# A change to a kernel

A Trainium2 kernel in raw Bass. Each change is traced through the code before it is run; then its result is given, and at the end why.

## The inputs

From the reference program:

~~~python
D_MODEL = 1024
BATCH = 1
SEQ = 512
DEPTH = 1
DEC_BATCH = 1
DEC_SEQ = 64
PAST_LEN = 256
CHUNK = 64
Q_BLOCK = 128
N_MEM = 256
FOX_HEADS = 8
FOX_HEAD_DIM = 64
FOX_WIDTH = FOX_HEADS * FOX_HEAD_DIM
MLA_HEADS = 8
MLA_NOPE_DIM = 64
MLA_ROPE_DIM = 32
MLA_V_DIM = 64
MLA_WIDTH = MLA_HEADS * MLA_V_DIM
MLA_Q_RANK = 384
MLA_KV_RANK = 256
MIX_WIDTH = FOX_WIDTH + MLA_WIDTH
MEM_HEADS = 4
MEM_HEAD_DIM = 128
MEM_WIDTH = MEM_HEADS * MEM_HEAD_DIM
D_FF = -(-8 * D_MODEL // (3 * 256)) * 256
ROPE_THETA = 10000.0
RMS_EPS = 1e-6
FORGET_BIAS_INIT = 3.0
FOX_SCALE = FOX_HEAD_DIM ** -0.5
MLA_SCALE = (MLA_NOPE_DIM + MLA_ROPE_DIM) ** -0.5
MEM_SCALE = MEM_HEAD_DIM ** -0.5
IN_SPLITS = (FOX_WIDTH, FOX_WIDTH, FOX_WIDTH, FOX_HEADS, MLA_Q_RANK, MLA_KV_RANK, MLA_ROPE_DIM)
IN_WIDTH = 3 * FOX_WIDTH + FOX_HEADS + MLA_Q_RANK + MLA_KV_RANK + MLA_ROPE_DIM
kernel_name = "hybrid_fox_mla_streaming_step"
~~~

The reference program's inputs, by name, type and shape:

~~~text
x_prompt: float32 [1, 512, 1024]
x_sample: float32 [1, 64, 1024]
mem_prompt: float32 [1, 256, 1024]
cache_fox_k: float32 [1, 1, 256, 8, 64]
cache_fox_v: float32 [1, 1, 256, 8, 64]
cache_fox_logf: float32 [1, 1, 256, 8]
cache_mla_ckv: float32 [1, 1, 256, 256]
cache_mla_kr: float32 [1, 1, 256, 32]
cache_mem_k: float32 [1, 1, 256, 4, 128]
cache_mem_v: float32 [1, 1, 256, 4, 128]
g_mix: float32 [1, 1024]
w_in: float32 [1, 1024, 2216]
b_f: float32 [1, 8]
g_cq: float32 [1, 384]
w_uq: float32 [1, 384, 768]
g_ckv: float32 [1, 256]
w_ukv: float32 [1, 256, 1024]
g_fox_out: float32 [1, 512]
g_mla_out: float32 [1, 512]
w_o: float32 [1, 1024, 1024]
g_mem_src: float32 [1, 1024]
w_mk: float32 [1, 1024, 512]
w_mv: float32 [1, 1024, 512]
g_mem: float32 [1, 1024]
w_mq: float32 [1, 1024, 512]
w_mo: float32 [1, 512, 1024]
g_ffn: float32 [1, 1024]
w_gate: float32 [1, 1024, 2816]
w_up: float32 [1, 1024, 2816]
w_down: float32 [1, 2816, 1024]
g_final: float32 [1024]
~~~

## The kernel

This version passes the check below. Parts that the changes do not touch are left out, as marked.

~~~python
from contextlib import ExitStack
import numpy as np
import concourse.bass as bass
from concourse import mybir
F32 = mybir.dt.float32
F32R = mybir.dt.float32r
BF16 = mybir.dt.bfloat16
ALU = mybir.AluOpType
ACT = mybir.ActivationFunctionType
AX = mybir.AxisListType.X
D = 1024
TP, TS = 512, 64
T = TP + TS
HT = T // 2
PAST = 256
NK = TP + PAST + TS
# ... lines 17 to 19 left out
NM, MH, MD = 256, 4, 128
FF = 2816
KT = D // 128
FT = FF // 128
TT = 5
# ... lines 25 to 28 left out
EPS = 1e-6
# ... lines 30 to 66 left out
G_MIX, G_CQ, G_CKV, G_OUT, G_MEM, G_FFN, G_FIN, G_SRC, G_BF = 0, 8, 11, 13, 21, 29, 37, 45, 53
C_GAIN, C_ID, C_TABQ, C_TABK, C_MASK = 0, 64, 192, 192 + T, 192 + 2 * T
C_END = C_MASK + 64 + 512 + 512
S_EPS, S_RCM, S_RC2, S_T10, S_F10, S_NMAX, S_SUM, S_RI, S_COL, S_RCC, S_MCOL, S_MRC = (
    0, 1, 6, 11, 21, 31, 36, (56, 80), 66, 71, 76, 78)
S_LSD, S_LRC = S_SUM, S_SUM + 10
LAST_W, LAST_N = 96, 3
LAST_S = (0, 3)
def tok(tt):
    return 128 if tt < 4 else TS
def build(nc, i_, o_, cum_dram):
    end = nc.sbuf_usable_end
    base = (nc.sbuf_base + 63) // 64 * 64
    def place(name, shape, dt, at):
        size = int(np.prod(shape[1:])) * (2 if dt == BF16 else 4)
        assert at + size <= end, (name, at, size, end)
        return nc.alloc_sbuf_tensor_at(name, list(shape), dt, offset=at), at + (size + 31) // 32 * 32
# ... lines 84 to 86 left out
    ident, c = place("ident", [128, 128], F32, c)
    gains, c = place("gains", [128, 64], F32, c)
    small, c = place("small", [128, 96], F32, c)
    ones, c = place("ones", [128, 8], F32, c)
    rstd, c = place("rstd", [128, T], F32, c)
    sqbase = c
    sqacc, c = place("sqacc", [128, TT * 128], F32, c)
# ... lines 94 to 96 left out
    hhi, c = place("hhi", [128, KT, T], F32R, c)
    lobase = c
    hlo, c = place("hlo", [128, KT, T], F32R, c)
# ... lines 100 to 106 left out
    evt, _ = place("evt", [128, T], F32, fbase)
    tabk, _ = place("tabk", [128, T], F32, c)
    rb, c = place("rb", [128, TT, 2, 64], F32, c)
    krf, c2 = place("krf", [128, NK], F32, c)
    osum, _ = place("osum", [64, T], F32, c)
    lfk, _ = place("lfk", [8, NK], F32, c)
    assert c2 <= fbase + 2 * WB * 4
    whi3, c2 = place("whi3", [128, WB], F32R, fbase)
    wlo3, c2 = place("wlo3", [128, WB], F32R, c2)
    xs, _ = place("xs", [128, KT, T], F32, xbase)
    vst, _ = place("vst", [128, 7, 512], F32, xbase)
    pt0, c2 = place("pt0", [128, 13 * 128 + 192], F32, xbase)
    pt1, c2 = place("pt1", [128, 13 * 128 + 192], F32, c2)
    assert c2 <= xbase + 14848
    pt = (pt0, pt1)
    probs, c2 = place("probs", [128, 1664], F32, xbase + 14848)
    assert c2 <= xbase + 21504
    xb, _ = place("xb", [128, KT, T], F32, xbase)
    mpt0, c2 = place("mpt0", [128, 1152], F32, xbase)
    mprobs, c2 = place("mprobs", [128, 5, 256], F32, c2)
    mpt1, c2 = place("mpt1", [128, 1152], F32, c2)
    mpt = (mpt0, mpt1)
    olof, _ = place("olof", [128, 8, T], F32, lobase)
    ncum, _ = place("ncum", [8, NK], F32, xbase + 14336)
# ... lines 131 to 133 left out
        t, c2 = place(f"q1{p}", [128, T], F32R, c)
        q1.append(t)
        t, _ = place(f"q2{p}", [128, T], F32R, c2)
        q2.append(t)
        t, c2 = place(f"qf{p}", [128, T], F32, c2)
        qf.append(t)
        t, c2 = place(f"k1{p}", [128, NK], F32R, c2)
# ... lines 141 to 145 left out
    fo, _ = place("fo", [128, 4, T], F32, vbase)
    maskf, c2 = place("maskf", [128, 64 + 512], F32, vbase + 9216)
    maskm, c2 = place("maskm", [128, 512], F32, c2)
    assert c2 <= vbase + 14336
    va, _ = place("va", [128, 2, 7, 4, 64], F32, vbase + 14336)
# ... lines 151 to 155 left out
    ckvlo, _ = place("ckvlo", [128, 2, NK], F32R, c)
    ckvf, c = place("ckvf", [128, 2, NK], F32, c)
    assert c <= rbase + 2 * FT * T * 4
    sq2, c2 = place("sq2", [128, TT * 128], F32, rbase + 3 * rsize + 2 * T * 4)
    bias, _ = place("bias", [8, 3, NK], F32R, rbase + 2 * rsize)
    qt, _ = place("qt", [128, T], F32, sqbase)
    kt, _ = place("kt", [128, NK], F32, tmpbase)
    xa, _ = place("xa", [128, KT, T], F32, cbase)
    memh, c2 = place("memh", [128, KT, NM], F32R, rbase)
    rmem, c2 = place("rmem", [128, NM], F32, c2)
    assert c2 <= rbase + rsize
    meml, _ = place("meml", [128, KT, NM], F32R, vbase)
    memf, _ = place("memf", [128, KT, NM], F32, vbase)
    msq, _ = place("msq", [128, KT, NM], F32, rbase + rsize)
    kmh, c2 = place("kmh", [128, MH, 512], F32R, rbase + rsize)
    kml, _ = place("kml", [128, MH, 512], F32R, c2)
    kmf, c2 = place("kmf", [128, MH, 512], F32, c2)
    vmf, c2 = place("vmf", [128, 4, 512], F32, c2 + 8192)
    assert c2 <= vbase
    mohi, c2 = place("mohi", [128, MH, T], F32R, vbase)
    mqh, c2 = place("mqh", [128, MH, T], F32R, vbase + 10240)
    mql, _ = place("mql", [128, MH, T], F32R, c2)
    mqf, c2 = place("mqf", [128, MH, T], F32, c2)
    assert c2 <= cbase
    molo, _ = place("molo", [128, MH, T], F32R, rbase)
    c2 = rbase + MH * T * 4
    assert c2 <= rbase + rsize
    hidf, c = place("hidf", [128, FT, T], F32, rbase)
    hidlo, _ = place("hidlo", [128, FT, T], F32R, rbase)
    hf, c2 = place("hf", [128, KT, T], F32, rbase + 4 * T * 4)
    tf, c2 = place("tf", [128, 4, 4, HT], F32, c2)
    assert c2 <= c
    th, tl = [], []
    for t in range(3):
        a, c = place(f"th{t}", [128, 4, HT], F32R, c)
        th.append(a)
        if t == 0:
            th0f, _ = place("th0f", [128, 4, HT], F32, c - 4 * HT * 4)
        if t == 1:
            th1f, _ = place("th1f", [128, 4, HT], F32, c - 4 * HT * 4)
            tl1f, _ = place("tl1f", [128, 4, HT], F32, c)
        if t == 2:
            tl2f, _ = place("tl2f", [128, 4, HT], F32, c)
        a, c = place(f"tl{t}", [128, 4, HT], F32R, c)
        tl.append(a)
    wraw2, c = place("wraw2", [128, 2, WB], F32, c)
# ... lines 202 to 210 stand in the diff
    s6, c2 = place("s6", [128, WB // 2], F32, xbase + KT * T * 4)
    assert c2 <= fbase
    hhif, _ = place("hhif", [128, KT, T], F32, hbase)
    with ExitStack() as ctx:
        ps = ctx.enter_context(nc.psum_tensor("ps", [128, 8, 512], F32))
        flat = ps[:, :, :].rearrange("p a b -> p (a b)")
        def sem(name):
            return ctx.enter_context(nc.semaphore(name))
# ... lines 219 to 226 left out
        def need(eng, s, value, i=0, per=0):
# ... lines 228 to 238 left out
        g_hi, g_lo, g_used = sem("g_hi"), sem("g_lo"), sem("g_used")
# ... lines 240 to 245 left out
        n_col, n_sd, n_rc, n_row, n_rs, s_rc2 = (sem("n_col"), sem("n_sd"), sem("n_rc"), sem("n_row"), sem("n_rs"),
                                                 sem("s_rc2"))
        r_x, r_sq, r_acc, r_hi, r_lo = sem("r_x"), sem("r_sq"), sem("r_acc"), sem("r_hi"), sem("r_lo")
# ... lines 249 to 277 left out
        s_gr, s_hf, s_silu = sem("s_gr"), sem("s_hf"), sem("s_silu")
# ... lines 279 to 285 stand in the diff
        h_lopool = s_kvacc, 1
        h_lovec = s_kr, 4
        h_hi = s_fe, 2
        e_sq = s_kvhi, 2
        e_acc = s_frc, 1
        def after(eng, counted, value):
            eng.wait_ge(counted[0], counted[1] + value)
# ... lines 293 to 315 left out
        x_low = slice(0, HT)
        x_high = slice(HT, T)
# ... lines 318 to 323 left out
        NW = FT - 2
        G = NW - 1
        V_LOW6, V_S4, V_C11, V_S2, V_S6, V_S3, V_C22, V_LOW2, V_LOW4, V_LOW3 = 1, 2, 3, 4, 5, 6, 7, 8, 9, 10
# ... lines 327 to 333 stand in the diff
        HI_AT = {0: 5, 1: 6, 2: 7, 4: 8, 3: 9, 5: 10, 6: 11}
        p_a21, p_s4, p_s2, p_s3 = ps[:, 7, :], ps[:, 6, :], ps[:, 5, :], ps[:, 4, :]
        ND = 4 * len(DOWN_K)
        D_KN = [k // 2 for k in DOWN_K]
# ... lines 338 to 344 stand in the diff
            D_VEC += [(s, "low6")] if s else []
            D_VEC += [(s + 1, "s4"), (s, "x3"), (s + 1, "s2"), (s + 1, "s6"), (s + 1, "s3"), (s, "x2"), (s, "x5"),
                      (s, "x4"), (s + 1, "low2"), (s + 1, "x1"), (s + 1, "low4"), (s + 1, "low3"), (s, "x6")]
        D_VEC += [(LA - 1, "x7"), (LA, "low6"), (LB, "s4"), (LA, "x3"), (LB, "s2"), (LB, "s6"), (LB, "s3"), (LB, "low2"), (LB, "x1"),
                  (LA, "x2"), (LA, "x4"), (LB, "low4"), (LB, "x3"), (LB, "low3"), (LA, "x6"), (LB, "low6"), (LB, "x2"), (LB, "x4"),
# ... lines 350 to 359 stand in the diff
                return 5 + 7 * (NW + LA) + ENDING.index((s, j)) + 1
            return U_AT[j] + 7 * (NW + s)
        def ff_used(p, j):
            return U_AT[j] + 7 * p
        def vec_at(s, name):
            return D_VEC.index((s, name)) + 1
        def hi_at(s, j):
            if (s, j) in END_HI:
# ... lines 368 to 394 stand in the diff
                   {0: used_at(3, 4), 2: used_at(3, 3), 1: used_at(3, 5), 4: used_at(3, 6), 3: used_at(3, 0), 5: used_at(3, 1),
                    6: used_at(3, 3)}]
# ... lines 397 to 420 left out
        def turns_made(eng, c, count):
            after(eng, h_turn, 4 * c + count)
        def reach(eng, s, base, per, p):
            p0, i = p
            if i is None:
                eng.wait_ge(s, base + per * p0)
            else:
                eng.wait_ge(s, i * (2 * per) + (base + per * p0))
        def back(p, n=1):
            return p[0] - n, p[1]
# ... lines 431 to 438 stand in the diff
# ... lines 439 to 504 left out
        def _(pe):
# ... lines 506 to 963 left out
            for c in range(4):
# ... lines 965 to 968 left out
                for k in range(KT):
# ... lines 970 to 977 left out
                    for half in range(2):
                        cc = slice(half * HT, half * HT + HT)
# ... lines 980 to 986 left out
            def summed(out, j, w, x, kn):
# ... lines 988 to 992 left out
                mm.then_inc(g_used, 1)
            def bank_of(j, e):
                return {0: e, 2: e, 3: e, 5: e, 1: 2, 4: 3, 6: 3}[j]
            def part(p, j):
                low_done(pe, j, p)
                if only(p, 0) and j in W_T:
                    pe.wait_ge(r_lo, W_T[j])
                if j == 0:
# ... lines 1001 to 1007 stand in the diff
                    if only(p, 0):
                        pe.wait_ge(s_hf, 1)
                    else:
# ... lines 1011 to 1017 stand in the diff
                    reach(pe, w_copy, 4, 4, p)
                else:
                    reach(pe, w_vec, V_0 + V_C22, V_N, p)
# ... lines 1021 to 1027 stand in the diff
                else:
                    down(0, 0)
                for j in (5, 6):
                    part(q, j)
            def down(s, j, bank=None):
# ... lines 1033 to 1037 left out
                else:
                    after(pe, d_vec, vec_at(s, f"low{j}"))
                if s % 4 == 0:
# ... lines 1041 to 1047 stand in the diff
                    if s:
                        after(pe, d_vec, vec_at(s - 1, "x2"))
                    else:
                        pe.wait_ge(w_vec, V_0 + V_N * G + V_C11)
                elif j == 4 and s < LB:
# ... lines 1053 to 1059 stand in the diff
                    after(pe, d_vec, vec_at(s, "x5"))
# ... lines 1061 to 1065 left out
                if bank is None:
                    bank = bank_of(j, s % 2)
# ... lines 1068 to 1075 left out
            for s in range(LA):
                for j in (2, 1, 4, 3):
                    down(s, j)
                down(s + 1, 0)
# ... lines 1080 to 1088 stand in the diff
                                              start=n0 == 0 and n == 0, stop=n0 == 2, skip_group_check=True)
                mm.then_inc(n_col, 1)
            def last_rows(half):
                pe.wait_ge(n_rc, 6 + half)
                for n in range(LAST_N):
                    at = S_LRC + LAST_S[half] + n
                    mm = nc.tensor.transpose(ps[:, 5 * half, LAST_W * n:LAST_W * n + LAST_W],
                                             small[0:LAST_W, at:at + 1].to_broadcast([LAST_W, 128]), ident[0:LAST_W, 0:LAST_W])
                mm.then_inc(n_row, 1)
            LAST_BANK = {(LA, 6): 7, (LB, 4): 4, (LB, 6): 6}
            for s, j in ENDING:
                if (s, j) == (LB, 6):
                    last_columns(0)
# ... lines 1102 to 1106 left out
        def _(act):
            copy = ACT.Copy
            def activation(out, src, func=copy, **kw):
                return nc.scalar.activation(out, src, func, **kw)
# ... lines 1111 to 1409 left out
            def op_high(j, p):
                raw = w_raw(p)
                if only(p, 0):
                    act.wait_ge(g_used, (1, 1, 2, 2, 3, 3, 4)[j])
                else:
                    ff_done(act, j, back(p))
                if j in (0, 1, 5):
                    act.wait_ge(w_load[p[0] % 2], 32 * (p[0] // 2 + 1)) if p[1] is None else \
                        act.wait_ge(w_load[p[0] % 2], p[1] * 32 + 32 * (p[0] // 2 + 1))
                    src = raw[:, 1, 512:1024] if j == 5 else raw[:, 0, 512 * j:512 * j + 512]
                else:
                    sums_done(act, {4: 2, 2: 6, 3: 3, 6: 6}[j], p)
                    src = weight_sum(j, p)
                activation(w_operand(0, j), src).then_inc(g_hi, 1)
# ... lines 1424 to 1433 left out
            def first_copy(p):
                ff_done(act, 0, p)
                if not only(p, 0):
                    reach(act, w_vec, V_0 - V_N + V_C11, V_N, p)
                activation(pp[0], ps[:, p[0] % 2, 0:HT]).then_inc(w_copy, 1)
# ... lines 1439 to 1448 stand in the diff
                activation(tmp2[:, 0, :], tmp2[:, 0, :], ACT.Silu).then_inc(s_silu, 1)
            first = (0, None)
# ... lines 1451 to 1457 left out
            op_high(4, first)
# ... lines 1459 to 1483 stand in the diff
                op_high(2, p)
                op_high(4, p)
                chain_copy(2, q)
                op_high(3, p)
                if last:
                    hidden_high(0, 4)
                    hidden_high(0, 3)
                    down_a21(1)
# ... lines 1492 to 1499 stand in the diff
# ... lines 1500 to 1505 left out
            def down_high(s, j):
                if s < LB or j not in (4, 6):
                    act.wait_ge(g_used, used_at(s - 1, j))
                else:
                    act.wait_ge(g_used, used_at(7, 5))
                if j in (0, 1, 5):
                    down_loaded(act, s)
                    src = down_raw(s, *((0, 0) if j == 0 else (0, 1) if j == 1 else (1, 1)))
                else:
                    after(act, d_vec, vec_at(s, {4: "s2", 2: "s6", 3: "s3", 6: "s6"}[j]))
                    src = down_sum(s, j)
                activation(down_operand(s, 0, j), src).then_inc(g_hi, 1)
            def pair_squares(b):
                after(act, d_vec, vec_at(8 + b, "x7"))
# ... lines 1520 to 1529 stand in the diff
                    window((1 + e, i))
# ... lines 1531 to 1539 stand in the diff
                    gate_silu((G, None))
# ... lines 1541 to 1544 left out
                for j in (0, 1, 2, 4, 3, 5):
                    if j == 5:
                        down_a21(s + 2)
                    down_high(s + 1, j)
# ... lines 1549 to 1579 stand in the diff
            def gain(g, j):
                return gains[:, g + j:g + j + 1]
# ... lines 1582 to 1586 left out
            v.memset(small[:, S_EPS:S_EPS + 1], EPS).then_inc(s_init, 1)
            def add_square(j):
                dve.wait_ge(s_sq, j + 1)
                need(dve, s_acc, j - 1)
                v.tensor_tensor(sqacc[:, 0:T], sqacc[:, 0:T], tmp2[:, j % 2, :], ALU.add).then_inc(s_acc, 1)
# ... lines 1592 to 1982 left out
            def t_sum(n, a, b):
                dve.wait_ge(x_hf, KT)
# ... lines 1985 to 1987 left out
            def t_rest(n):
                dve.wait_ge(r_hi, 16 + n + 1)
                v.tensor_tensor(t_lo[n], tf[:, T_OF[n] - 1, :, :], f(t_hi[n]), ALU.subtract).then_inc(r_lo, 1)
            gt, ut = tmp2[:, 0, :], tmp2[:, 1, :]
            def early_gate(t):
                dve.wait_ge(g_used, 2 * t + 1)
                v.tensor_tensor(halves(gt), two(2 * t), halves(rstd[:, :]), ALU.mult).then_inc(s_gr, 1)
# ... lines 1995 to 2000 stand in the diff
# ... lines 2001 to 2010 left out
                v.tensor_tensor(weight_sum(4, p), a21, a22, ALU.add).then_inc(w_vec, 1)
# ... lines 2012 to 2023 left out
            first = (0, None)
# ... lines 2025 to 2032 left out
            dve.wait_ge(n_rs, 5)
# ... lines 2034 to 2041 left out
# ... lines 2042 to 2067 stand in the diff
            def window(q):
                p = back(q, -1)
                if not only(q, 0):
                    gate_high(back(q))
                op_rest(6, q)
                weight_sum_4(p)
                if not only(q, 0):
                    hidden(back(q))
                gate_low(q)
                weight_sums(p)
                up_high(q)
# ... lines 2079 to 2093 stand in the diff
                if s > 1:
# ... lines 2095 to 2097 left out
                v.tensor_tensor(down_sum(s, 4), ps[:, 7, 0:down_w(s)], down_raw(s, 1, 1), ALU.add).then_inc(d_vec[0], 1)
# ... lines 2099 to 2105 left out
            def down_low(s, j):
                dve.wait_ge(g_hi, hi_at(s, j))
# ... lines 2108 to 2115 stand in the diff
                v.tensor_tensor(xb[:, m, cols], ps[:, bank, 0:HT], xb[:, m, cols], ALU.add).then_inc(d_vec[0], 1)
            def x1(s):
                added(s, 0, s % 2, 0, x_low)
            def x2(s):
# ... lines 2120 to 2124 left out
            def x5(s):
                added(s, 4, 3 if s < LB else 4, 1, x_high, "x4" if s >= LA else None)
            def x6(s):
                added(s, 5, s % 2, 1, x_low)
            def x7(s):
# ... lines 2130 to 2134 left out
            for s in range(LA):
# ... lines 2136 to 2150 left out
                down_low(s + 1, 4)
# ... lines 2152 to 2158 stand in the diff
            x3(LA)
# ... lines 2160 to 2177 left out
            def reciprocals(half):
                dve.wait_ge(n_sd, 6 + half)
# ... lines 2180 to 2205 stand in the diff
            def rest(b):
# ... lines 2207 to 2338 left out
            pool.wait_ge(r_lo, 16)
# ... lines 2340 to 2342 left out
            def op_low(j, p):
                raw = w_raw(p)
# ... lines 2345 to 2371 stand in the diff
                    a, b = src[6], quarter(hidf, c, 0, x_high)
                elif j == 2:
                    turns_made(pool, c, 1)
                    a, b = src[6], src[4]
                else:
                    turns_made(pool, c, 3)
                    a, b = src[1], src[2]
                if j in T_PLACE[c]:
                    pool.wait_ge(g_used, T_PLACE[c][j])
                g.tensor_tensor(src[j], a, b, ALU.subtract).then_inc(h_turn[0], 1)
            def hidden_low(c, j):
# ... lines 2383 to 2437 stand in the diff
                need(sp, f_lo, b - 1)
# ... lines 2439 to 2565 left out
            def down_load(s):
                at = 2 * sum(down_w(n) * 2 for n in range(s))
                w = 2 * down_w(s)
                for r in range(2):
                    sp.dma_start(w_raw((NW + s, None))[:, r, 0:w], i_["w_down"][:, at + w * r:at + w * r + w])\
                        .then_inc(w_load[(NW + s) % 2], 16)
# ... lines 2572 to 2575 left out
            for n in range(2, NW + ND):
# ... lines 2577 to 2579 left out
# ... lines 2580 to 2590 stand in the diff
                sp.wait_ge(s_kst[p], 16)
# ... lines 2592 to 2598 stand in the diff
# ... lines 2599 to 2602 left out
    half = RD // 2
# ... lines 2604 to 2607 left out
    both = np.concatenate([cos, cos, -sin, sin], 1).T
# ... lines 2609 to 2622 left out
    first = np.concatenate([krf, cq[:, 0:256]], 1)
# ... lines 2624 to 2671 left out
    for at, gain in ((G_MIX, g_mix), (G_CQ, g_cq), (G_CKV, g_ckv), (G_OUT, g_fox_out), (G_OUT + 4, g_mla_out), (G_MEM, g_mem),
                     (G_FFN, g_ffn), (G_FIN, g_final), (G_SRC, g_mem_src)):
# ... lines 2674 to 2711 left out
~~~

## The check

Each version is built for the chip and then run in the instruction-level simulator with its race detector on. The run must end, and the outputs must be finite and agree with the reference within bounds. A version can fail by a data race, a semaphore race, a deadlock, NaN or inf, wrong values, a read of memory that it has not written, or a refusal by the build. The simulator fills memory that was never written with NaN and refuses most reads of bytes that still belong to an earlier tile.

## Change 1, to the kernel above

~~~diff
--- before.py
+++ after.py
@@ -202,9 +202,7 @@
     ss, c2 = place("ss", [128, 4, WB // 2], F32, c)
     pa, c2 = place("pa", [128, 4, HT], F32R, c)
     paf, _ = place("paf", [128, 4, HT], F32, c)
-    pbf, _ = place("pbf", [128, 4, HT], F32, c2)
     pb, c = place("pb", [128, 4, HT], F32R, c2)
-    stdr, _ = place("stdr", [128, T], F32, c)
     x4f, _ = place("x4f", [128, 4, HT], F32, c)
     x4r, c = place("x4r", [128, 4, HT], F32R, c)
     pp = (tmp2[:, 1, 0:HT], sqacc[:, 0:HT], sqacc[:, HT:T])
@@ -279,7 +277,7 @@
         w_load = [sem("w_load0"), sem("w_load1")]
         w_vec, w_copy, t_f, x_hf = sem("w_vec"), sem("w_copy"), sem("t_f"), sem("x_hf")
         s_y, s_yst, s_xg = sem("s_y"), sem("s_yst"), sem("s_xg")
-        s_stdr, x_scaled, x_init, w_hid = sem("s_stdr"), sem("x_scaled"), sem("x_init"), sem("w_hid")
+        s_eg, s_yp, w_hid = sem("s_eg"), sem("s_yp"), sem("w_hid")
         d_vec = s_lat, 4
         d_a21 = s_kvsq, 2
         h_turn = s_xa1, 16
@@ -327,7 +325,7 @@
         V_0, V_N = 7, 10
         V_SUM = {4: V_S4, 2: V_S2, 6: V_S6, 3: V_S3}
         V_LOW = {2: V_LOW2, 4: V_LOW4, 3: V_LOW3}
-        H_C12, H_SCALE, H_LOW, H_HIGH = 1, 2, 3, 4
+        H_C12, H_SCALE, H_AGAIN, H_LOW, H_HIGH, H_N = 1, 2, 3, 4, 5, 5
         W_POOL = {0: 1, 1: 2, 5: 3}
         W_STARTS = (0, 1, 4)
         U_AT = {0: 3, 2: 6, 1: 7, 4: 8, 3: 9, 5: 11, 6: 12}
@@ -338,7 +336,7 @@
         LA, LB = ND - 2, ND - 1
         ENDING = [(LA, 2), (LA, 1), (LB, 0), (LA, 3), (LB, 2), (LA, 5), (LB, 1), (LB, 3), (LA, 4), (LB, 5), (LA, 6), (LB, 4),
                   (LB, 6)]
-        END_HI = [(LB, 0), (LA, 6), (LB, 1), (LB, 2), (LB, 4), (LB, 3), (LB, 6), (LB, 5)]
+        END_HI = [(LB, 0), (LA, 6), (LB, 1), (LB, 2), (LB, 4), (LB, 6), (LB, 3), (LB, 5)]
         D_VEC = [(0, "x1")]
         for s in range(ND - 2):
             D_VEC += [(s - 1, "x7")] if s else []
@@ -350,10 +348,10 @@
                   (LA, "x5"), (LA, "x8"), (LB, "x6"), (LA, "x7"), (LB, "x5"), (LB, "x8"), (LB, "x7")]
         T_NEEDS = {0: 1, 1: 4, 2: 4, 3: 2, 4: 3, 5: 4, 6: 3}
         TURNS = {4: 1, 3: 2, 2: 3, 5: 4}
-        LOW_POOL = [(0, 0), (0, 2), (0, 1), (0, 3), (0, 5), (0, 6), (1, 0), (1, 2), (1, 1), (1, 4), (1, 3), (1, 5), (1, 6),
+        LOW_POOL = [(0, 0), (0, 2), (0, 1), (0, 3), (0, 5), (0, 6), (1, 0), (1, 2), (1, 1), (1, 3), (1, 5),
                     (2, 0), (2, 2), (2, 1), (2, 4), (2, 3), (2, 5), (2, 6)]
-        LOW_VEC = [(0, 4)]
-        HIGH = [(0, 0), (0, 2), (0, 1), (0, 4), (0, 3), (0, 5), (0, 6), (1, 0), (1, 2), (1, 1), (1, 4), (1, 3), (1, 5), (1, 6),
+        LOW_VEC = [(0, 4), (1, 4), (1, 6)]
+        HIGH = [(0, 0), (0, 2), (0, 1), (0, 4), (0, 3), (0, 5), (0, 6), (1, 0), (1, 4), (1, 2), (1, 1), (1, 6), (1, 3), (1, 5),
                 (2, 0), (2, 1), (2, 6), (2, 2), (2, 4), (2, 3), (2, 5)]
         def used_at(s, j):
             if (s, j) in ENDING:
@@ -368,27 +366,28 @@
                 return 4 + 6 + 7 * (NW + LA) + END_HI.index((s, j)) + 1
             return HI_AT[j] + 7 * (NW + s)
         def hid_at(t):
-            return 4 * (t - 2) + H_HIGH
+            return H_N * (t - 2) + H_HIGH
         def quarter(tile, c, row, cols):
             k0 = sum(DOWN_K[:c]) + D_KN[c] * row
             return tile[:, k0:k0 + D_KN[c], cols]
         def turns(c, real):
             hid = hidf if real else hidlo
-            t1, t2, t4 = (((x4f, paf, pbf) if real else (x4r, pa, pb)), ((tl2f, th1f, tl1f) if real else (tl[2], th[1], tl[1])),
-                          ((x4f, pbf, th0f) if real else (x4r, pb, th[0])))[c]
+            own = hhif if real else hhi
+            t1, t2, t4 = (((x4f, paf) if real else (x4r, pa)) + (own[:, 0:4, x_low],), (tl2f, th1f, tl1f) if real else (tl[2], th[1], tl[1]),
+                          (x4f if real else x4r, own[:, 0:4, x_low], th0f if real else th[0]))[c]
             k = D_KN[c]
             return {4: t1[:, 0:k, :], 2: t2[:, 0:k, :], 5: t4[:, 0:k, :], 3: quarter(hid, c, 0, x_high),
                     0: quarter(hid, c, 0, x_low), 1: quarter(hid, c, 1, x_low), 6: quarter(hid, c, 1, x_high)}
         D_SRC = [turns(c, True) for c in range(3)]
         D_LO = [turns(c, False) for c in range(3)]
-        D_HI = [{0: hhi[:, 0:4, x_low], 2: hlo[:, 0:4, x_low], 1: th[0][:, :, :], 4: tl[0][:, :, :], 3: hhi[:, 4:8, x_low],
+        D_HI = [{0: pb[:, :, :], 2: hlo[:, 0:4, x_low], 1: th[0][:, :, :], 4: tl[0][:, :, :], 3: hhi[:, 4:8, x_low],
                  5: hlo[:, 4:8, x_low], 6: th[2][:, :, :]},
                 {0: hhi[:, 0:4, x_high], 2: hlo[:, 0:4, x_high], 1: hhi[:, 4:8, x_high], 4: hlo[:, 4:8, x_high],
-                 3: hhi[:, 0:4, x_low], 5: hlo[:, 0:4, x_low], 6: pa[:, :, :]},
+                 3: pb[:, :, :], 5: hlo[:, 0:4, x_low], 6: pa[:, :, :]},
                 {0: tl[0][:, 0:3, :], 2: hhi[:, 4:7, x_low], 1: hlo[:, 4:7, x_low], 4: th[2][:, 0:3, :], 3: hidlo[:, 0:3, x_low],
                  5: hidlo[:, 4:7, x_low], 6: hidlo[:, 0:3, x_high]}]
-        T_PLACE = [{}, {4: ff_used(G, 4), 2: ff_used(G, 3), 5: ff_used(G, 3)}, {4: used_at(3, 4), 2: used_at(3, 5), 5: used_at(3, 1)}]
-        D_PLACE = [{0: ff_used(G, 0), 2: ff_used(G, 0), 1: ff_used(G, 2), 4: ff_used(G, 2), 3: ff_used(G, 1), 5: ff_used(G, 1),
+        T_PLACE = [{5: ff_used(G, 0)}, {4: ff_used(G, 4), 2: ff_used(G, 3), 5: ff_used(G, 3)}, {4: used_at(3, 4), 2: used_at(3, 5), 5: used_at(3, 1)}]
+        D_PLACE = [{2: ff_used(G, 0), 1: ff_used(G, 2), 4: ff_used(G, 2), 3: ff_used(G, 1), 5: ff_used(G, 1),
                     6: ff_used(G, 4)},
                    {0: ff_used(G, 5), 2: ff_used(G, 5), 1: ff_used(G, 6), 4: ff_used(G, 6), 3: used_at(3, 0), 5: used_at(3, 2),
                     6: used_at(3, 2)},
@@ -431,8 +430,8 @@
         def only(p, n):
             return p[1] is None and p[0] == n
         def ff_done(eng, j, p):
-            if only(p, 0) and j == 0:
-                eng.wait_ge(g_used, 5)
+            if only(p, 0) and j in (0, 2):
+                eng.wait_ge(g_used, 5 + j)
             else:
                 reach(eng, g_used, U_AT[j], 7, p)
         def weight_sum(j, p):
@@ -1001,7 +1000,7 @@
                     if p[0] < 2 and p[1] is None:
                         pe.wait_ge(s_gr, 1)
                     else:
-                        reach(pe, w_hid, H_LOW - 8, 4, p)
+                        reach(pe, w_hid, H_LOW - 2 * H_N, H_N, p)
                 elif j == 2:
                     reach(pe, w_copy, 1, 4, p)
                 elif j == 1:
@@ -1011,7 +1010,7 @@
                         reach(pe, w_vec, V_0 - V_N + V_C11, V_N, p)
                 elif j == 4:
                     if not only(p, 0):
-                        reach(pe, w_hid, H_C12 - 4, 4, p)
+                        reach(pe, w_hid, H_C12 - H_N, H_N, p)
                 elif j == 3:
                     reach(pe, w_copy, 3, 4, p)
                 elif j == 5:
@@ -1021,7 +1020,7 @@
                 summed(ps[:, bank_of(j, p[0] % 2), 0:HT], j, lambda k: [w_operand(lo, j)[:, 128 * k:128 * k + 128] for lo in (0, 1)],
                        lambda k: [t[:, k, :] for t in W_X[j]], 4)
             def window(q):
-                for j in (2, 1, 4, 3):
+                for j in (1, 2, 4, 3) if only(q, 0) else (2, 1, 4, 3):
                     part(q, j)
                 if not only(q, G):
                     part(back(q, -1), 0)
@@ -1041,7 +1040,7 @@
                     low_is_made(pe, c, j)
                 if j == 0:
                     if s < 2:
-                        pe.wait_ge(w_hid, 4 * (NW + s - 2) + H_LOW)
+                        pe.wait_ge(w_hid, H_N * (NW + s - 2) + H_LOW)
                     else:
                         after(pe, d_vec, vec_at(s - 2, "x6"))
                 elif j == 1:
@@ -1053,7 +1052,7 @@
                     if s:
                         after(pe, d_vec, vec_at(s - 1, "x7"))
                     else:
-                        pe.wait_ge(w_hid, 4 * G + H_C12)
+                        pe.wait_ge(w_hid, H_N * G + H_C12)
                 elif j == 4:
                     after(pe, d_vec, vec_at(LB, "low3"))
                 elif j == 6 and s < LA:
@@ -1080,9 +1079,10 @@
                 for j in (5, 6):
                     down(s, j)
             def last_columns(half):
-                after(pe, e_acc, 6 + 2 * half)
-                after(pe, e_sq, 4 + 2 * half)
-                for n0, source in enumerate((sqacc[:, 0:T], hidf[:, 14, :], hidf[:, 15, :])):
+                after(pe, e_acc, 5 + 2 * half)
+                for n0, source in enumerate((sqacc[:, 0:T], hidf[:, 15, :], hidf[:, 14, :])):
+                    if n0:
+                        after(pe, e_sq, 4 if half == 0 else 5 + n0)
                     for n in range(LAST_N):
                         at = HT * half + LAST_W * n
                         mm = nc.tensor.matmul(ps[0:LAST_W, 2 + half, n:n + 1], source[:, at:at + LAST_W], ones[:, 0:1],
@@ -1439,10 +1439,10 @@
             def chain_copy(n, q):
                 ff_done(act, n + 1, q)
                 if n == 1 and not only(q, 0):
-                    reach(act, w_hid, H_C12 - 4, 4, q)
+                    reach(act, w_hid, H_C12 - H_N, H_N, q)
                 activation(pp[n], ps[:, q[0] % 2, 0:HT]).then_inc(w_copy, 1)
             def gate_silu(q):
-                reach(act, w_hid, H_SCALE, 4, q)
+                reach(act, w_hid, H_SCALE, H_N, q)
                 activation(tmp2[:, 0, :], tmp2[:, 0, :], ACT.Silu).then_inc(s_silu, 1)
             def early_silu(t):
                 act.wait_ge(s_gr, t + 1)
@@ -1459,25 +1459,26 @@
             op_high(3, first)
             op_high(5, first)
             early_silu(1)
+            first_copy(first)
             act.wait_ge(g_used, 4)
             t_high(3)
-            first_copy(first)
             quarter_copy((1, None))
             def hidden_high(c, j):
                 if j in TURNS:
                     turns_made(act, c, TURNS[j])
                 else:
                     act.wait_ge(w_hid, hid_at((7, 15, 21)[c]))
-                act.wait_ge(g_used, D_PLACE[c][j])
+                if j in D_PLACE[c]:
+                    act.wait_ge(g_used, D_PLACE[c][j])
                 activation(D_HI[c][j], D_SRC[c][j]).then_inc(h_hi[0], 1)
             def window(q):
                 p = back(q, -1)
                 last = only(q, G)
                 op_high(6, q)
+                op_high(0, p)
                 if not only(q, 0):
                     gate_silu(back(q))
                 chain_copy(1, q)
-                op_high(0, p)
                 if last:
                     hidden_high(0, 1)
                 op_high(1, p)
@@ -1492,8 +1493,9 @@
                 else:
                     first_copy(p)
                     quarter_copy(back(q, -2))
-                if only(q, G - 1):
+                if only(q, G - 2):
                     hidden_high(0, 0)
+                elif only(q, G - 1):
                     hidden_high(0, 2)
                 op_high(5, p)
             def down_a21(s):
@@ -1520,10 +1522,10 @@
                 activation(hidf[:, 8 + 2 * b:10 + 2 * b, :], xb[:, 2 * b:2 * b + 2, :], ACT.Square).then_inc(e_sq[0], 1)
             def gains_on(m, cols):
                 activation(xb[:, m, cols], xb[:, m, cols], scale=gains[:, G_FIN + m:G_FIN + m + 1]).then_inc(s_xg, 1)
-            def half_squares(b, cols, names):
+            def half_squares(m0, m1, cols, names):
                 for s, name in names:
                     after(act, d_vec, vec_at(s, name))
-                activation(hidf[:, 8 + 2 * b:10 + 2 * b, cols], xb[:, 2 * b:2 * b + 2, cols], ACT.Square).then_inc(e_sq[0], 1)
+                activation(hidf[:, 8 + m0:8 + m1, cols], xb[:, m0:m1, cols], ACT.Square).then_inc(e_sq[0], 1)
             window((0, None))
             with act.Fori(0, NW // 2 - 2) as i:
                 for e in range(2):
@@ -1531,9 +1533,9 @@
             window((G - 2, None))
             window((G - 1, None))
             window((G, None))
-            HIGH_AT = {(0, 6): ((0, 5), (0, 6)), (1, 0): ((1, 0),), (2, 1): ((1, 2), (1, 1)), (2, 3): ((1, 4),), (3, 1): ((1, 3),),
-                       (3, 5): ((1, 5), (1, 6)), (5, 0): ((2, 0),), (5, 1): ((2, 1),), (5, 5): ((2, 6),), (6, 1): ((2, 2),),
-                       (6, 3): ((2, 4),), (7, 1): ((2, 3),), (7, 3): ((2, 5),)}
+            HIGH_AT = {(0, 6): ((0, 5),), (0, 0): ((0, 6),), (1, 0): ((1, 0),), (2, 0): ((1, 4),), (2, 1): ((1, 2),), (2, 3): ((1, 1),),
+                       (3, 0): ((1, 6),), (3, 1): ((1, 3),), (3, 3): ((1, 5),), (5, 0): ((2, 0),), (5, 1): ((2, 1),),
+                       (5, 5): ((2, 6),), (6, 1): ((2, 2),), (6, 3): ((2, 4),), (7, 1): ((2, 3),), (7, 3): ((2, 5),)}
             for s in range(LA):
                 if s == 0:
                     op_high(6, (NW, None))
@@ -1549,31 +1551,41 @@
                     for made in HIGH_AT.get((s, j), ()):
                         hidden_high(*made)
                 if s == LA - 1:
+                    down_high(LB, 0)
                     activation(small[0:96, S_LSD:S_LSD + 1], small[0:96, S_EPS:S_EPS + 1], ACT.Sqrt)
-                    pair_squares(0)
-                    down_high(LB, 0)
             down_high(LA, 6)
-            for j in (1, 2, 4, 3, 6):
+            for j in (1, 2, 4, 6):
                 down_high(LB, j)
+            pair_squares(0)
+            down_high(LB, 3)
             pair_squares(1)
-            act.wait_ge(e_sq[0], e_sq[1] + 1)
-            gains_on(0, slice(0, T))
-            gains_on(1, slice(0, T))
             down_high(LB, 5)
-            act.wait_ge(e_sq[0], e_sq[1] + 2)
-            gains_on(2, slice(0, T))
-            gains_on(3, slice(0, T))
-            half_squares(2, x_low, ((LA, "x2"), (LA, "x6")))
-            half_squares(3, x_low, ((LB, "x6"),))
+            after(act, e_sq, 2)
+            for m in range(4):
+                gains_on(m, slice(0, T))
+            half_squares(4, 6, x_low, ((LA, "x2"), (LA, "x6")))
+            half_squares(6, 8, x_low, ((LB, "x6"),))
+            after(act, e_sq, 4)
+            for m in range(4, 8):
+                gains_on(m, x_low)
             def last_root(half):
                 act.wait_ge(n_col, 6 + half)
                 at = S_LSD + LAST_S[half]
-                activation(small[0:LAST_W, at:at + LAST_N], ps[0:LAST_W, 2 + half, 0:LAST_N], ACT.Sqrt, scale=1.0 / D)\
-                    .then_inc(n_sd, 1)
-            half_squares(2, x_high, ((LA, "x7"),))
+                activation(small[0:LAST_W, at:at + LAST_N], ps[0:LAST_W, 2 + half, 0:LAST_N], ACT.Sqrt,
+                           bias=small[0:LAST_W, S_EPS:S_EPS + 1], scale=1.0 / D).then_inc(n_sd, 1)
+            def last_row(half):
+                act.wait_ge(n_row, 6 + half)
+                activation(hidf[:, 8 + half, 0:HT], ps[:, 5 * half, 0:HT]).then_inc(n_rs, 1)
+            half_squares(4, 6, x_high, ((LA, "x7"),))
+            half_squares(7, 8, x_high, ((LB, "x5"),))
             last_root(0)
-            half_squares(3, x_high, ((LB, "x7"),))
+            half_squares(6, 7, x_high, ((LB, "x7"),))
+            last_row(0)
             last_root(1)
+            after(act, e_sq, 7)
+            gains_on(6, x_high)
+            gains_on(7, x_high)
+            last_row(1)
         @block.vector
         def _(dve):
             v = nc.vector
@@ -1995,6 +2007,8 @@
             def early_hidden(t):
                 dve.wait_ge(g_used, 2 * t + 2)
                 dve.wait_ge(s_silu, t + 1)
+                v.tensor_tensor(gt, gt, rstd[:, :], ALU.mult).then_inc(s_eg, 1)
+                dve.wait_ge(s_eg, t + 1)
                 v.tensor_tensor(halves(hidf[:, t, :]), two(2 * t + 1), halves(gt), ALU.mult).then_inc(s_hf, 1)
                 dve.wait_ge(s_hf, t + 1)
             def weight_sum_4(p):
@@ -2042,26 +2056,27 @@
             op_rest(3, first)
             early_hidden(1)
             t_rest(3)
-            v.reciprocal(stdr[:, :], rstd[:, :]).then_inc(s_stdr, 1)
             def gate_low(q):
                 reach(dve, w_copy, 1, 4, q)
                 ff_done(dve, 1, q)
                 if not only(q, 0):
-                    reach(dve, w_hid, H_LOW - 4, 4, q)
+                    reach(dve, w_hid, H_LOW - H_N, H_N, q)
                 v.tensor_tensor(gt[:, x_low], ps[:, 2, 0:HT], pp[0], ALU.add).then_inc(w_vec, 1)
             def up_high(q):
                 reach(dve, w_copy, 4, 4, q)
                 if not only(q, 0):
-                    reach(dve, w_hid, H_HIGH - 4, 4, q)
+                    reach(dve, w_hid, H_HIGH - H_N, H_N, q)
                 v.tensor_tensor(ut[:, x_high], ps[:, 3, 0:HT], pp[2], ALU.add).then_inc(w_vec, 1)
             def gate_high(q):
                 ff_done(dve, 6, q)
                 v.tensor_tensor(gt[:, x_high], ps[:, 3, 0:HT], pp[1], ALU.add).then_inc(w_hid, 1)
-                reach(dve, w_hid, H_C12, 4, q)
+                reach(dve, w_hid, H_C12, H_N, q)
                 v.tensor_tensor(gt, gt, rstd[:, :], ALU.mult).then_inc(w_hid, 1)
             def hidden(q):
                 reach(dve, s_silu, 3, 1, q)
+                v.tensor_tensor(gt, gt, rstd[:, :], ALU.mult).then_inc(w_hid, 1)
                 ff_done(dve, 5, q)
+                reach(dve, w_hid, H_AGAIN, H_N, q)
                 t = q[0] + 2 if q[1] is None else 2 * q[1] + (q[0] + 2)
                 v.tensor_tensor(hidf[:, t, x_low], ps[:, q[0] % 2, 0:HT], gt[:, x_low], ALU.mult).then_inc(w_hid, 1)
                 v.tensor_tensor(hidf[:, t, x_high], gt[:, x_high], ut[:, x_high], ALU.mult).then_inc(w_hid, 1)
@@ -2079,15 +2094,25 @@
                 op_rest(2, p)
                 op_rest(4, p)
                 op_rest(3, p)
-            window((0, None))
-            with dve.Fori(0, NW // 2 - 1) as i:
-                for e in range(2):
-                    window((1 + e, i))
-            window((G, None))
+            def hidden_turn(c, j):
+                turns_made(dve, c, TURNS[j] - 1)
+                if j in T_PLACE[c]:
+                    dve.wait_ge(g_used, T_PLACE[c][j])
+                src = D_SRC[c]
+                a, b = (src[6], src[4]) if j == 2 else (src[1], src[2])
+                v.tensor_tensor(src[j], a, b, ALU.subtract).then_inc(h_turn[0], 1)
             def hidden_low(c, j):
                 turns_made(dve, c, T_NEEDS[j])
                 high_is_made(dve, c, j)
                 v.tensor_tensor(D_LO[c][j], D_SRC[c][j], f(D_HI[c][j]), ALU.subtract).then_inc(h_lovec[0], 1)
+            window((0, None))
+            with dve.Fori(0, NW // 2 - 2) as i:
+                for e in range(2):
+                    window((1 + e, i))
+            window((G - 2, None))
+            window((G - 1, None))
+            hidden_turn(0, 5)
+            window((G, None))
             def down_sum_4(s):
                 down_loaded(dve, s)
                 after(dve, d_a21, s)
@@ -2108,8 +2133,6 @@
                 v.tensor_tensor(down_operand(s, 1, j), down_sum(s, j), f(down_operand(s, 0, j)), ALU.subtract).then_inc(d_vec[0], 1)
             def added(s, j, bank, odd, cols, behind=None):
                 dve.wait_ge(g_used, used_at(s, j))
-                if s == 0:
-                    dve.wait_ge(x_scaled, KT)
                 if behind:
                     after(dve, d_vec, vec_at(s, behind))
                 m = 2 * (s % 4) + odd
@@ -2152,7 +2175,11 @@
                 down_low(s + 1, 3)
                 x6(s)
                 if s == 1:
-                    v.reciprocal(rstd[:, :], rstd[:, :]).then_inc(s_stdr, 1)
+                    hidden_turn(1, 2)
+                elif s == 2:
+                    hidden_low(1, 4)
+                elif s == 3:
+                    hidden_low(1, 6)
             x7(LA - 1)
             down_low(LA, 6)
             down_sum_4(LB)
@@ -2180,26 +2207,22 @@
                 at = LAST_S[half]
                 v.reciprocal(small[0:LAST_W, S_LRC + at:S_LRC + at + LAST_N], small[0:LAST_W, S_LSD + at:S_LSD + at + LAST_N])\
                     .then_inc(n_rc, 1)
-            def outputs(half, first):
+            def outputs(half):
                 cc = (x_low, x_high)[half]
                 row = ps[:, 5 * half, 0:HT]
                 dve.wait_ge(n_row, 6 + half)
-                if first:
-                    dve.wait_ge(s_xg, 4)
-                    v.tensor_tensor(xb[:, 0:4, cc], xb[:, 0:4, cc], row.unsqueeze(1).to_broadcast([128, 4, HT]), ALU.mult)\
-                        .then_inc(s_y, 1)
-                else:
-                    after(dve, e_sq, 4 + 2 * half)
-                    for m in range(4, 8):
-                        v.scalar_tensor_tensor(xb[:, m, cc], xb[:, m, cc], gain(G_FIN, m), row, ALU.mult, ALU.mult)\
-                            .then_inc(s_y, 1)
+                dve.wait_ge(s_xg, 4)
+                v.tensor_tensor(xb[:, 0:4, cc], xb[:, 0:4, cc], row.unsqueeze(1).to_broadcast([128, 4, HT]), ALU.mult)\
+                    .then_inc(s_y, 1)
             reciprocals(0)
             x7(LB)
-            outputs(0, True)
+            outputs(0)
             reciprocals(1)
-            outputs(0, False)
-            outputs(1, True)
-            outputs(1, False)
+            outputs(1)
+            after(dve, e_sq, 5)
+            for m in (4, 5):
+                v.scalar_tensor_tensor(xb[:, m, x_high], xb[:, m, x_high], gain(G_FIN, m), ps[:, 5, 0:HT], ALU.mult, ALU.mult)\
+                    .then_inc(s_y, 1)
         @block.gpsimd
         def _(pool):
             g = nc.gpsimd
@@ -2345,27 +2368,12 @@
                 reach(pool, g_hi, HI_AT[j], 7, p)
                 src = raw[:, 1, 512:1024] if j == 5 else raw[:, 0, 512 * j:512 * j + 512]
                 g.tensor_tensor(w_operand(1, j), src, f(w_operand(0, j)), ALU.subtract).then_inc(g_lo, 1)
-            def x_divided(m):
-                if m == 0:
-                    pool.wait_ge(s_stdr, 1)
-                    pool.wait_ge(r_lo, 16)
-                    pool.wait_ge(r_hi, 16)
-                    pool.wait_ge(r_sq, 16)
-                    pool.wait_ge(x_hf, KT)
-                g.tensor_tensor(xb[:, m, :], xb[:, m, :], stdr[:, :], ALU.mult).then_inc(x_scaled, 1)
-            def square_start():
-                pool.wait_ge(w_hid, hid_at(21))
-                pool.wait_ge(s_stdr, 2)
-                g.tensor_tensor(sqacc[:, 0:T], rstd[:, :], rstd[:, :], ALU.mult).then_inc(x_init, 1)
-                pool.wait_ge(x_init, 1)
-                g.tensor_scalar(sqacc[:, 0:T], sqacc[:, 0:T], EPS * D / 128, 1.0, ALU.mult, ALU.mult).then_inc(x_init, 1)
             def hidden_turn(c, j):
                 src = D_SRC[c]
                 if j == 4:
                     pool.wait_ge(w_hid, hid_at((7, 15, 21)[c]))
                     if c == 0:
                         pool.wait_ge(s_hf, 2)
-                        pool.wait_ge(x_scaled, KT)
                     a, b = quarter(hidf, c, 0, x_high), src[0]
                 elif j == 3:
                     turns_made(pool, c, 1)
@@ -2383,55 +2391,66 @@
                 turns_made(pool, c, T_NEEDS[j])
                 high_is_made(pool, c, j)
                 g.tensor_tensor(D_LO[c][j], D_SRC[c][j], f(D_HI[c][j]), ALU.subtract).then_inc(h_lopool[0], 1)
-            TURN_AT = {12: 4, 13: 3, 14: 2, 15: 5}
+            TURN_AT = {12: 4, 13: 3, 14: 2}
             for n in range(NW + 1):
                 p = (n, None)
                 op_low(0, p)
+                if n == NW:
+                    hidden_low(0, 2)
                 op_low(1, p)
-                if 1 <= n <= KT:
-                    x_divided(n - 1)
-                elif n in TURN_AT:
+                if n in TURN_AT:
                     hidden_turn(0, TURN_AT[n])
+                elif n == G:
+                    hidden_low(0, 0)
                 elif n == NW:
-                    hidden_low(0, 0)
-                    hidden_low(0, 2)
                     hidden_low(0, 1)
+                    hidden_low(0, 3)
                 op_low(5, p)
             def down_rest(s, j):
                 pool.wait_ge(g_hi, hi_at(s, j))
                 src = down_raw(s, *((0, 0) if j == 0 else (0, 1) if j == 1 else (1, 1)))
                 g.tensor_tensor(down_operand(s, 1, j), src, f(down_operand(s, 0, j)), ALU.subtract).then_inc(g_lo, 1)
-            def pair_acc(b, cols, count):
+            def squares_added(m, cols, count, nth_):
                 after(pool, e_sq, count)
-                for n in range(2):
-                    if count > 1 or n:
-                        after(pool, e_acc, 2 * ((1, 2, 3, 5).index(count)) + n)
-                    else:
-                        pool.wait_ge(x_init, 2)
-                    g.tensor_tensor(sqacc[:, cols], sqacc[:, cols], hidf[:, 8 + 2 * b + n, cols], ALU.add).then_inc(e_acc[0], 1)
-            MADE_AT = {(0, 0): ((hidden_low, 0, 5), (hidden_low, 0, 6)),
-                       (1, 1): ((hidden_turn, 1, 4), (hidden_turn, 1, 3), (hidden_turn, 1, 2)),
-                       (2, 1): ((hidden_turn, 1, 5), (hidden_low, 1, 0), (hidden_low, 1, 2)),
-                       (3, 1): ((hidden_low, 1, 1), (hidden_low, 1, 4), (hidden_low, 1, 3)),
-                       (4, 0): ((hidden_low, 1, 5), (hidden_low, 1, 6)), (4, 1): ((hidden_turn, 2, 4),),
+                if nth_ == 1:
+                    pool.wait_ge(w_hid, hid_at(21))
+                    other = hidf[:, 9, cols]
+                else:
+                    after(pool, e_acc, nth_ - 1)
+                    other = sqacc[:, cols]
+                g.tensor_tensor(sqacc[:, cols], other, hidf[:, 8 + m, cols], ALU.add).then_inc(e_acc[0], 1)
+            MADE_AT = {(0, 0): ((hidden_low, 0, 5), (hidden_low, 0, 6)), (1, 1): ((hidden_turn, 1, 4), (hidden_turn, 1, 3)),
+                       (2, 1): ((hidden_turn, 1, 5), (hidden_low, 1, 0)), (3, 1): ((hidden_low, 1, 2), (hidden_low, 1, 1)),
+                       (4, 0): ((hidden_low, 1, 5),), (4, 1): ((hidden_turn, 2, 4),),
                        (5, 1): ((hidden_turn, 2, 3), (hidden_turn, 2, 2), (hidden_turn, 2, 5)),
                        (6, 1): ((hidden_low, 2, 0), (hidden_low, 2, 2), (hidden_low, 2, 1)),
                        (7, 1): ((hidden_low, 2, 4), (hidden_low, 2, 3), (hidden_low, 2, 5)), (8, 0): ((hidden_low, 2, 6),)}
-            hidden_low(0, 3)
             for s in range(LA):
+                if s == 4:
+                    hidden_low(1, 3)
                 for j in (0, 1, 5):
                     down_rest(s + 1, j)
                     for work, c, k in MADE_AT.get((s, j), ()):
                         work(c, k)
-                    if (s, j) == (1, 5):
-                        square_start()
             down_rest(LB, 0)
-            pair_acc(0, slice(0, T), 1)
             down_rest(LB, 1)
-            pair_acc(1, slice(0, T), 2)
+            whole = slice(0, T)
+            squares_added(0, whole, 1, 1)
+            squares_added(2, whole, 2, 2)
+            squares_added(3, whole, 2, 3)
             down_rest(LB, 5)
-            pair_acc(2, x_low, 3)
-            pair_acc(2, x_high, 5)
+            squares_added(4, x_low, 3, 4)
+            squares_added(5, x_low, 3, 5)
+            squares_added(4, x_high, 5, 6)
+            squares_added(5, x_high, 5, 7)
+            def outputs(half, m0):
+                cc = (x_low, x_high)[half]
+                pool.wait_ge(n_rs, 6 + half)
+                pool.wait_ge(s_xg, 8 + 2 * half)
+                g.tensor_tensor(xb[:, m0:8, cc], xb[:, m0:8, cc],
+                                hidf[:, 8 + half, 0:HT].unsqueeze(1).to_broadcast([128, 8 - m0, HT]), ALU.mult).then_inc(s_yp, 1)
+            outputs(0, 4)
+            outputs(1, 6)
         @block.sync
         def _(sp):
             def load(b):
@@ -2580,11 +2599,10 @@
                 else:
                     down_load(n - NW)
             y = o_["y"].rearrange("p (k n) -> p k n", k=KT)
-            for half in range(2):
-                cc = (x_low, x_high)[half]
-                for count, j0, j1 in ((1, 0, 4), (3, 4, 6), (5, 6, 8)):
-                    sp.wait_ge(s_y, 5 * half + count)
-                    sp.dma_start(y[:, j0:j1, cc], xb[:, j0:j1, cc]).then_inc(s_yst, 16)
+            for signal, count, j0, j1, cc in ((s_y, 1, 0, 4, x_low), (s_yp, 1, 4, 8, x_low), (s_y, 2, 0, 4, x_high),
+                                              (s_y, 4, 4, 6, x_high), (s_yp, 2, 6, 8, x_high)):
+                sp.wait_ge(signal, count)
+                sp.dma_start(y[:, j0:j1, cc], xb[:, j0:j1, cc]).then_inc(s_yst, 16)
             sp.wait_ge(s_kvst, 16)
             sp.wait_ge(s_vst, 32)
             for p in range(4):
@@ -2592,7 +2610,7 @@
             sp.wait_ge(s_mkst, 16)
             sp.wait_ge(s_mvst, 16)
             sp.wait_ge(s_out, 32)
-            sp.wait_ge(s_yst, 6 * 16)
+            sp.wait_ge(s_yst, 5 * 16)
 def constants():
     c = np.zeros((128, C_END), np.float32)
     r = np.arange(128)
~~~

### Trace

1. Hunks in order.
- SBUF: `pbf` and `stdr` go, so `x4f`/`x4r` keep their place after `pb`.
- Semaphores: `s_stdr`, `x_scaled`, `x_init` go; `s_eg`, `s_yp` arrive.
- `w_hid` steps 5 per tile (`H_AGAIN`, `H_N`).
- `END_HI` swaps (LB,6) and (LB,3). `LOW_POOL`, `LOW_VEC`, `HIGH` are reordered.
- `turns` puts operands in `hhif`/`hhi[:, 0:4, x_low]`; `D_HI` uses `pb`; `T_PLACE[0]` gains 5; `D_PLACE[0]` loses 0.
- `ff_done` first tile: j=0 waits 5, j=2 waits 7. PE window 0 runs (1,2,4,3).
- `last_columns`: new `e_acc`/`e_sq` counts, sources 15 then 14.
- ACT: `first_copy` and `op_high(0,p)` move earlier; `hidden_high(0,0)` at G-2; new `HIGH_AT`; new ending with `gains_on`, eps bias, `last_row`.
- DVE: second `rstd` multiply; `hidden_turn`; new `hidden_low` calls; new `outputs`.
- Pool: `x_divided`, `square_start`, `pair_acc` go; `squares_added`, `outputs` arrive.
- SP: five `y` stores, `s_yst` 80.

2. Constants: NW=20, G=19, `DOWN_K` sums to 22 with quarters 4,4,3, so ND=12, LA=10, LB=11. Chunk c serves s=4c..4c+3.

3. Does `w_hid` count agree? Per tile q: add (1), multiply (2), multiply (3), low (4), high (5). `hid_at(7)`=30, `hid_at(15)`=70, `hid_at(21)`=100=5·20. The H_AGAIN multiply waits `s_silu` 3+q; the low multiply waits `H_AGAIN`; the high one follows it. `early_hidden` waits `s_eg` t+1 after its own multiply. Each read of `gt` has a count behind it.

4. PE window 0. Early parts give `g_used` 1..4, part(0,0) gives 5, then j=1 gives 6, j=2 gives 7. `ff_done(.,1,first)` waits `U_AT[1]`=7 and `ff_done(.,2,first)` waits 7, so both are covered. `U_AT[0]+7`=10 is part(1,0) after 4 (8) and 3 (9), unchanged. `first_copy(first)` waits 5 ahead of `t_high(3)`; whether part(0,0) needs `t_high(3)` rests on `W_T`, which is left out.

5. Does `HIGH` match ACT issue order? (0,0) at window 17, (0,2) at 18, (0,1),(0,4),(0,3) at 19. In the s loop j runs (0,1,2,4,3,5); `HIGH_AT[(0,6)]` is handled in left-out lines 1541–1544. The sequence is (0,5), (0,6), (1,0), (1,4), (1,2), (1,1), (1,6), (1,3), (1,5), then (2,0), (2,1), (2,6), (2,2), (2,4), (2,3), (2,5). This equals the list. The ending issues (LB,0),(LA,6),(LB,1),(LB,2),(LB,4),(LB,6),(LB,3),(LB,5), equal to `END_HI`.

6. Pool order: (0,0) at n=19, (0,2),(0,1),(0,3) at n=20, (0,5),(0,6) at s=0, (1,0) at s=2, (1,2),(1,1) at s=3, (1,3) at the top of s=4, (1,5) at (4,0), then chunk 2. This equals `LOW_POOL`. DVE issues (1,4) at s=2 and (1,6) at s=3.

7. Is `h_turn`, now raised by Pool and DVE, ambiguous? Chunk 0: Pool gives 1,2,3; DVE waits `turns_made(dve,0,3)` and gives 4. Chunk 1: Pool turn 4 gives 5, turn 3 gives 6, DVE waits 6 and gives 7, Pool turn 5 waits 4+3=7 and gives 8. Pool's turn (1,4) waits `w_hid` 70 and `T_PLACE[1][4]`=`ff_used(G,4)`=141. DVE's increment 4 comes after `g_used` 136 in DVE order, before DVE window G. Part (G,4) waits `w_hid` H_C12−5+95=91, raised by `gate_high(18)` inside DVE window G, after the turn. So increment 5 follows increment 4 in issue through that chain. Chunk 2's turn 2 stays on Pool and waits only count 1, as its printed branch shows, all on one engine. The counts have one source each.

8. `D_HI[0][0]` is now `pb`, written at window 17 with no `g_used` wait. `pb` lies at c2 after `pa`, while `ss` of size 4·WB/2·4 bytes is placed at the same `c` as `pa`. Whether `ss` reaches into `pb`, and when it is last used, depends on WB and left-out lines. In the old code Pool wrote `pbf` at n=15 with `T_PLACE[0]` empty, so those bytes were free by then; the new write waits `hid_at(7)` and sits later in ACT order, after waits on tile 17. `pb` is rewritten as `D_HI[1][3]` behind `used_at(3,0)`, the last read of chunk 0 operand 0.

9. `hhif[:, 0:4, x_low]` as turn 5 of chunk 0. DVE writes it after `g_used` 136, the last part (G,0) that the old `D_PLACE[0][0]` also named for these bytes. Can this deadlock? Part(19,0) waits `w_hid` H_LOW−10+95=89, raised by `hidden(17)` in DVE window 18, and `low_done` of Pool's `op_low(0,19)`, which needs ACT `op_high(0,19)` in window 18. Parts (18,j) before it need DVE work of windows 17 and 18. All precede the turn. As chunk 2's turn 2 it waits `used_at(3,5)`, the last read of chunk 0's low operand 5. Closed.

10. DVE `hidden_turn(1,2)` writes `th1f` after `ff_used(G,3)`, reads `src[6]` and `src[4]`; count 6 implies Pool's turn 4 and its `w_hid` 70 wait. `hidden_low(1,6)` at the end of s=3 needs ACT (1,6) at (3,0), which waits `used_at(3,2)`, reached early in s=3. PE reads it at down(4,6), later.

11. `e_sq` order: pair 0 (1), pair 1 (2), m4–5 low (3), m6–7 low (4), m4–5 high (5), m7 high (6), m6 high (7). Half 0 waits `e_acc` 5 and `e_sq` 4; half 1 waits `e_acc` 7, `e_sq` 6 for `hidf[:,15]` and 7 for `hidf[:,14]`. The sums cover m0..5 in `sqacc` plus 6 and 7. `half_squares(7,8,x_high,(LB,"x5"))`: `x5` writes m=7 x_high behind "x4"; `x7`'s body is left out, and it still guards m6.

12. `squares_added(0,…,1,1)` writes `sqacc` from `hidf[:,9]+hidf[:,8]` after `w_hid` 100, when `pp[1]`, `pp[2]` are spent, so no unwritten read remains.

13. `last_row(0)` writes `hidf[:,8,0:HT]` after `n_row` 6, which follows `last_columns(0)` and `e_acc` 5, so Pool's first add has read slots 8 and 9. But ACT reads `ps[:,0,0:HT]` there, and DVE `outputs(0)` reads `row = ps[:, 0, 0:HT]`, both gated only by `n_row` 6 (DVE also `s_xg` 4, long met). Nothing orders them. For half 1, `last_row(1)`, `outputs(1)` and the two `scalar_tensor_tensor` all read bank 5 after `n_row` 7. The Trainium skill, "PSUM — Partial Sum Buffer", states that two engines on one bank and quadrant collide, reads against reads included. DVE has no wait on `n_rs` 6 or 7, and ACT has none on `s_y`.

14. `gains_on` writes of `xb` wait `e_sq` 2, 4, 7; `s_xg` reaches 4, 8, 10, matching Pool's 8+2·half. DVE's m4,5 x_high writes wait `e_sq` 5. SP counts `s_y` 1,2,4 and `s_yp` 1,2 come from single engines, and five stores give 80. Pool reads only SBUF.

15. Values: hidden = (up raw)·silu(g·rstd)·rstd, `xb` is unscaled, eps enters through the Sqrt bias. The algebra is consistent.

16. Weighing. Counts, lists and buffer reuse close. The one open place is step 13: ACT and DVE read PSUM bank 0, then bank 5, released by the same `n_row` value with no edge between them. This missing order holds on every schedule, and the check lists a PSUM bank conflict as a data race. The forecast is a race at `last_row(0)` against `outputs(0)`; the doubt is whether read against read is flagged.

Verdict before the run: it fails with a data race (chance of passing: 42 in 100).

### Result

The version failed with a data race.

~~~text
PsumBankConflict: PSUM bank conflict (core 0): Activation READ(ps) and the earlier DVE READ(ps) both use PSUM bank 0, partitions 0-31, and nothing orders them: the earlier instruction is DVE instruction #1066 and engine Activation is only synchronized with DVE instructions through #1065.
Prior Instruction I-9125 : DVE TensorTensor wait:S[s_xg]>=4 out=[dt.float32@xb_75_set:[[4608, 128], [576, 4], [1, 288]]] in=[dt.float32@xb_75_set:[[4608, 128], [576, 4], [1, 288]], dt.float32@ps_set:[[4096, 128], [0, 4], [1, 288]]] op=AluOpType.mult  update:S[s_y]++1
Current Instruction I-6982 : ACT Activation wait:S[n_row]>=6 out=[dt.float32@hidf_129_set+4608:[[12672, 128], [1, 288]]] in=[dt.float32@ps_set:[[4096, 128], [1, 288]], 0, 1, 0] func=ActivationFunctionType.Copy  update:S[n_rs]++1
~~~

## Trying a fix

Step 13 of the trace found it: the DVE TensorTensor waiting `s_xg` 4 is `outputs(0)`, and the Activation waiting `n_row` 6 is `last_row(0)`, both reading bank 0. The repair here is to order the two engines in each half; `n_rs`, raised by `last_row`, does so once `outputs` waits for it, and also covers the later bank 5 reads.

~~~diff
--- before.py
+++ after.py
@@ -2212,4 +2212,5 @@
                 row = ps[:, 5 * half, 0:HT]
                 dve.wait_ge(n_row, 6 + half)
+                dve.wait_ge(n_rs, 6 + half)
                 dve.wait_ge(s_xg, 4)
                 v.tensor_tensor(xb[:, 0:4, cc], xb[:, 0:4, cc], row.unsqueeze(1).to_broadcast([128, 4, HT]), ALU.mult)\
~~~

The DVE now reads bank 0 after `last_row(0)` completes, and bank 5, in both `scalar_tensor_tensor` too, after `last_row(1)`. The risk is a cycle, but each `last_row` needs only `x7(LB)` and the `reciprocals` of its half, which the DVE issues before the new wait. Counts 6 and 7 are those that Pool already uses. What remains is a second fault that the first one hid, likely in the reused buffers or the shared counts. Chance of passing: 82 in 100.

The patched version passed the check.

The patched version passed in the simulator, not on a chip. The run confirms that one edge from ACT to DVE per half suffices. It cures the fault; bank 5 was never tested alone. It gives up overlap: `outputs(1)` now also waits behind `gains_on(6, x_high)` and `gains_on(7, x_high)`. "Needs only" is false: `last_row` also rests on Pool's `e_acc` sums and PE's transposes. Making `last_row` wait on `s_y` was another place.

## Why change 1 failed

The deciding rule is in the Trainium skill, "PSUM — Partial Sum Buffer": two engines on one bank and quadrant collide, read against read included. Before the change the DVE reads were safe because DVE alone read that row. A chip would be harmed when the reads overlap: the same page reports a collision error and mostly wrong data for colliding readers (not run here).

The trace in hindsight. Step 13 decided it. The result settles the doubt in step 16: the checker flags read against read. Step 16 is false where it says that the check lists a PSUM bank conflict as a data race: the printed check names a data race and no bank conflict, and only the result shows that one counts as the other. The second conflict named in step 13, on bank 5, was not reported, since the message names the bank 0 pair and no other; the patched version orders both banks. Steps 2, 4, 5, 8, 9 and 11 rested partly on left-out lines: `DOWN_K`, `W_T`, the handling of `HIGH_AT[(0, 6)]`, `low_done`, `WB` and the body of `x7`.

To carry over. When a change gives a PSUM result a second reader on another engine, check that the two reads use different banks or quadrants, or that one waits, directly or through a chain of waits, on the other's completion. The same holds where either access is a write. A shared wait on the producer orders neither reader against the other.
